# A change to a kernel

A Trainium2 kernel in raw Bass. Each change is traced through the code before it is run; then its result is given, and at the end why.

## The inputs

From the reference program:

~~~python
D_MODEL = 1024
BATCH = 1
SEQ = 2048
DEPTH = 1
DEC_BATCH = 8
DEC_SEQ = 16
PAST_LEN = 256
CHUNK = 64
CONV_WIDTH = 4
RMS_EPS = 1e-6
MIX_WIDTH = D_MODEL
LRU_WIDTH = MIX_WIDTH // 4
LRU_BLOCKS = 4
LRU_BLOCK = LRU_WIDTH // LRU_BLOCKS
LRU_C = 8.0
SSD_INNER = MIX_WIDTH // 4
SSD_HEAD_DIM = 64
SSD_HEADS = SSD_INNER // SSD_HEAD_DIM
SSD_GROUPS = 2
SSD_STATE = 128
SSD_CONV_DIM = SSD_INNER + 2 * SSD_GROUPS * SSD_STATE
GDN_WIDTH = MIX_WIDTH // 4
GDN_HEAD_DIM = 64
GDN_HEADS = GDN_WIDTH // GDN_HEAD_DIM
GDN_CONV_DIM = 3 * GDN_WIDTH
S5_WIDTH = MIX_WIDTH - LRU_WIDTH - SSD_INNER - GDN_WIDTH
S5_GROUP_CH = 16
S5_GROUPS = S5_WIDTH // S5_GROUP_CH
S5_STATE = 64
MEM_TOKENS = 256
MEM_HEADS = 4
MEM_HEAD_DIM = D_MODEL // MEM_HEADS
FFN_HIDDEN = ((8 * D_MODEL + 3 * 256 - 1) // (3 * 256)) * 256
IN_SIZES = (LRU_WIDTH, LRU_WIDTH, SSD_INNER, SSD_CONV_DIM, SSD_HEADS,
            GDN_CONV_DIM, GDN_WIDTH, GDN_HEADS, GDN_HEADS, S5_WIDTH)
IN_COLS = sum(IN_SIZES)
~~~

The reference program's inputs, by name, type and shape:

~~~text
x_prompt: float32 [1, 2048, 1024]
x_sample: float32 [8, 16, 1024]
mem_prompt: float32 [1, 256, 1024]
state_lru_h: float32 [1, 8, 256]
cache_lru_conv: float32 [1, 8, 3, 256]
state_ssd: float32 [1, 8, 4, 64, 128]
cache_ssd_conv: float32 [1, 8, 3, 768]
state_gdn: float32 [1, 8, 4, 64, 64]
cache_gdn_conv: float32 [1, 8, 3, 768]
state_s5_re: float32 [1, 8, 16, 64]
state_s5_im: float32 [1, 8, 16, 64]
cache_mem_k: float32 [1, 8, 256, 4, 256]
cache_mem_v: float32 [1, 8, 256, 4, 256]
norm_mix_g: float32 [1, 1024]
w_in: float32 [1, 1024, 2828]
w_out: float32 [1, 1024, 1024]
lru_conv_w: float32 [1, 4, 256]
lru_conv_b: float32 [1, 256]
lru_w_r: float32 [1, 4, 64, 64]
lru_b_r: float32 [1, 256]
lru_w_i: float32 [1, 4, 64, 64]
lru_b_i: float32 [1, 256]
lru_lambda: float32 [1, 256]
ssd_conv_w: float32 [1, 4, 768]
ssd_conv_b: float32 [1, 768]
ssd_dt_bias: float32 [1, 4]
ssd_a_log: float32 [1, 4]
ssd_d: float32 [1, 4]
ssd_norm_g: float32 [1, 256]
gdn_conv_w: float32 [1, 4, 768]
gdn_dt_bias: float32 [1, 4]
gdn_a_log: float32 [1, 4]
gdn_norm_g: float32 [1, 64]
s5_a_re: float32 [1, 16, 64]
s5_a_im: float32 [1, 16, 64]
s5_log_dt: float32 [1, 16]
s5_b_re: float32 [1, 16, 64, 16]
s5_b_im: float32 [1, 16, 64, 16]
s5_c_re: float32 [1, 16, 16, 64]
s5_c_im: float32 [1, 16, 16, 64]
s5_d: float32 [1, 256]
s5_w_glu: float32 [1, 256, 256]
s5_b_glu: float32 [1, 256]
norm_mem_g: float32 [1, 1024]
norm_cross_g: float32 [1, 1024]
w_cq: float32 [1, 1024, 1024]
w_ck: float32 [1, 1024, 1024]
w_cv: float32 [1, 1024, 1024]
w_co: float32 [1, 1024, 1024]
norm_ffn_g: float32 [1, 1024]
w_ffn_gate: float32 [1, 1024, 2816]
w_ffn_up: float32 [1, 1024, 2816]
w_ffn_down: float32 [1, 2816, 1024]
norm_final_g: float32 [1024]
~~~

## The kernel

This version passes the check below. Parts that the changes do not touch are left out, as marked.

~~~python
from contextlib import ExitStack
import numpy as np
import concourse.bass as bass
from concourse import mybir
F32 = mybir.dt.float32
F32R = mybir.dt.float32r
ACT = mybir.ActivationFunctionType
ALU = mybir.AluOpType
AX_X = mybir.AxisListType.X
P = 128
D = 1024
KD = D // P
# ... lines 13 to 18 left out
HEADS, HD = 4, 256
# ... lines 20 to 24 left out
U_TILES, GATE, CONV, DU = 18, 0, 2, 16
N_CONV = 14
# ... lines 27 to 38 left out
_PAR = [("conv_w", 4 * N_CONV), ("conv_b", N_CONV), ("s5_d", 2), ("b_glu", 2), ("b_r", 2), ("b_i", 2),
# ... lines 40 to 69 left out
        self.eng, self.times, self.counts = eng, times, counts
# ... lines 71 to 85 left out
def program(nc, t):
    ctx = ExitStack()
    with ctx:
# ... lines 89 to 93 left out
        banks = ctx.enter_context(nc.psum_tensor("banks", [P, 8, 512], F32))
# ... lines 95 to 107 left out
        def pcol(name, k=0, n=1):
            return par[:, PAR[name][0] + k:PAR[name][0] + k + n]
# ... lines 110 to 150 left out
        with ExitStack() as st:
# ... lines 152 to 154 left out
            for name, cols in dict(
                    u=U_TILES * 152, cv=N_CONV * P, z=512, sz=512, cur=TS_COLS, lg=8 * P, dec=8 * P, decs=512,
                    tok_x=512, tok_qk=512, tok_v=256, xdt=256, xw=256, xsd=256, sc=512, yo=256, ys=256,
                    ytm=512, sqk=512, n8=16, qkn=512, kb=256, qd=256, wk=256, kd=256, vb=256, chT=8 * P,
                    MT=512, ML=7 * 512, ST=4 * 256, X=512, qkd=512, uu=256, wT=256, delta=256, gz=256,
                    th=512, la=256, lt=256, lb=256, hs=256, gg=256, bre=1024, bim=1024, p1=1024, p2=1024,
                    p3=1024, p4=1024, s5y=256, s5t=256, ych=1024, tmp8=128, tk=8 * 64, decay5=8 * P, c5=4 * 64,
# ... lines 162 to 232 left out
        def load_a(eng, c, slot, src):
# ... lines 234 to 238 left out
            eng.dma_start(a_raw[:], src).then_inc(a_loaded, 16)
        def split_hi_a(eng, c, slot):
# ... lines 241 to 243 left out
            eng.activation(a_hi[slot][:], a_raw[:], ACT.Copy).then_inc(a_hi_s[slot], 1)
# ... lines 245 to 248 left out
        def load_b(eng, c, src):
            c.b_lo.next()
            eng.wait_ge(b_lo_s, c.b_lo.value(1))
            eng.dma_start(b_raw[:], src).then_inc(b_loaded, 16)
        def split_hi_b(eng, c):
# ... lines 254 to 256 left out
            eng.activation(b_hi[:], b_raw[:], ACT.Copy).then_inc(b_hi_s, 1)
# ... lines 258 to 269 left out
        def pe_columns(eng, c, slot, grp, new_h=False):
# ... lines 271 to 458 left out
        def act_norm(eng, c, grp, need, final=False):
            for g, (c0, n) in enumerate(grp):
# ... lines 461 to 471 left out
                eng.activation(rms[:, 0:n], banks[:, 4, 0:n], ACT.Sqrt, bias=eps[:], scale=1.0 / D).then_inc(rms_done, 1)
# ... lines 473 to 475 left out
                for k in range(KD):
                    eng.wait_ge(hf_done, c.hf.next())
                    eng.activation(hh[:, k, c0:c0 + n], hf[:, k % 2, 0:n], ACT.Copy).then_inc(hh_done, 1)
# ... lines 479 to 493 left out
        def act_out_columns(eng, c, slot, grp):
            eng.wait_ge(stage_stored[slot], c.stage_stored[slot].value())
            c.stage_stored[slot].n += 1
            for g, (c0, n) in enumerate(grp):
                for mt in range(2):
                    b = 2 * g + mt
                    bank_in(eng, c, b)
                    eng.activation(stage[slot][:, mt, c0:c0 + n], banks[:, b, 0:n], ACT.Copy).then_inc(free_s[b], 1)
            eng.drain().then_inc(stage_full[slot], 1)
        def act_out_tokens(eng, c, slot, tiles):
# ... lines 504 to 506 left out
            for i in range(tiles):
                bank_in(eng, c, i % 4)
                eng.activation(out[:, i * 256:i * 256 + 256], banks[:, i % 4, 0:256], ACT.Copy).then_inc(free_s[i % 4], 1)
# ... lines 510 to 523 left out
        def act_stage_a(eng, c, p):
# ... lines 525 to 530 left out
            eng.activation(ws_hi[:].rearrange("p k c -> p (k c)"), ws[:], ACT.Copy).then_inc(ws_hi_done, 1)
# ... lines 532 to 541 left out
        def act_attend(eng, c, p, slot, grp):
# ... lines 543 to 545 left out
            def weights(i):
                eng.wait_ge(p_max, c.p_max.next())
                eng.activation(pr[:, i % 2, :], banks[:, 4 + i % 2, 0:MEM], ACT.Exp, bias=soft[:, i % 2, 1:2],
# ... lines 549 to 551 left out
            def turned(i):
                bank_in(eng, c, 6 + i % 2)
                out = pt[:, :, i * P:i * P + P]
                eng.activation(out, banks[:, 6 + i % 2, 0:MEM].rearrange("p (a b) -> p a b", a=2),
                               ACT.Copy).then_inc(free_s[6 + i % 2], 1)
# ... lines 557 to 562 left out
            if sample:
# ... lines 564 to 567 left out
                eng.activation(prs_t[:].rearrange("p a b c -> p (a b c)"), banks[:, 4, 0:SEQS * 2 * SEQ_LEN],
                               ACT.Copy).then_inc(free_s[4], 1)
            eng.drain().then_inc(pt_done, 1)
        def act_stage_b(eng, c, p):
# ... lines 572 to 576 left out
            for g, (c0, n) in enumerate(grp):
                for k in range(KD):
                    eng.activation(hh[:, k, c0:c0 + n], x[:, k, c0:c0 + n], ACT.Copy).then_inc(hh_done, 1)
# ... lines 580 to 585 left out
            for h in range(HEADS):
                for g, (c0, n) in enumerate(grp):
                    for mt in range(2):
                        b = 2 * g + mt
                        bank_in(eng, c, b)
                        eng.activation(q[:, mt, c0:c0 + n], banks[:, b, 0:n], ACT.Copy,
                                       scale=HD ** -0.5).then_inc(free_s[b], 1)
# ... lines 593 to 595 left out
                for g, (c0, n) in enumerate(grp):
                    for e in range(2):
                        b = 2 * g + e
                        bank_in(eng, c, b)
                        eng.activation(g_hi[:, e, c0:c0 + n], banks[:, b, 0:n], ACT.Copy)
# ... lines 601 to 614 left out
            def up():
                for g, (c0, n) in enumerate(grp):
                    eng.wait_ge(up_done, c.up.next())
                    eng.activation(g_hi[:, :, c0:c0 + n], stage[0][:, :, c0:c0 + n], ACT.Copy).then_inc(g_hi_done, 1)
# ... lines 619 to 638 left out
        def dve_norm(eng, c, grp, gain, final=False):
# ... lines 640 to 643 left out
            for g, (c0, n) in enumerate(grp):
# ... lines 645 to 648 left out
                for k in range(KD):
                    if final:
                        eng.scalar_tensor_tensor(x[:, k, c0:c0 + n], x[:, k, c0:c0 + n], pcol(gain, k), rstd[:, 0:n],
# ... lines 652 to 658 left out
                    eng.scalar_tensor_tensor(hf[:, k % 2, 0:n], x[:, k, c0:c0 + n], pcol(gain, k), rstd[:, 0:n],
# ... lines 660 to 698 left out
        def dve_attend(eng, c, p, grp):
# ... lines 700 to 717 left out
            if p == len(PASSES) - 1:
# ... lines 719 to 725 left out
                eng.tensor_tensor(w, s, top.unsqueeze(2).to_broadcast([SEQ_LEN, SEQS, MEM]), ALU.subtract)
# ... lines 727 to 734 left out
                eng.tensor_tensor(w, w, inv.unsqueeze(2).to_broadcast([SEQ_LEN, SEQS, MEM]), ALU.mult)
# ... lines 736 to 829 left out
        def sp_stage_kv(eng, c):
            eng.dma_start(x[:, :, 0:MEM], t["mem_t"]).then_inc(x_loaded, 16)
            def store(n):
# ... lines 833 to 838 left out
                else:
                    j = (n - 4) * 256
                    dst = t["p_mem_v"].rearrange("(t p) e -> p t e", p=P)[:, :, j:j + 256]
                    src = stage[slot][:].rearrange("p a b -> p (a b)")[:, 0:512].rearrange("p (t e) -> p t e", t=2)
                    eng.dma_start(dst, src).then_inc(stage_stored[slot], 16)
# ... lines 844 to 851 left out
        def sp_stage_a(eng, c, p):
# ... lines 853 to 858 left out
            def store(i, slot, tokens=None):
                eng.wait_ge(stage_full[slot], c.stage[slot].next())
                c.stage_stored[slot].n += 1
                if tokens is None:
                    dst = u_dram[:, bass.ds(i * 2, 2), 3 + t0:3 + t0 + n]
                    src = stage[slot][:, :, 0:n]
                else:
                    dst = z_dram[t0:t0 + n, tokens * 256:tokens * 256 + 256].rearrange("(t p) c -> p t c", p=P)
                    src = stage[slot][:].rearrange("p a b -> p (a b)")[:, 0:nt * 256].rearrange("p (t c) -> p t c", t=nt)
                eng.dma_start(dst, src).then_inc(stage_stored[slot], 16)
# ... lines 869 to 878 left out
        def sp_stage_b(eng, c, p):
# ... lines 880 to 882 left out
            eng.wait_ge(ms["y_out"], 1 + 16 * PASSES[p][1])
# ... lines 884 to 906 left out
                    for name in ("k_cache_t", "v_cache"):
                        for s in range(SEQS):
                            c.kvs_used[s % KVS].next()
                            eng.wait_ge(kvs_used[s % KVS], c.kvs_used[s % KVS].value(1))
                            eng.dma_start(kvs[:, s % KVS, :], t[name][h, s]).then_inc(kvs_loaded[s % KVS], 16)
            load_b(eng, c, t["w_b"][4])
            with Loop(eng, ROUNDS - 1, [(x, 1) for x in c.a_lo] + [(c.b_lo, 1)]) as i:
                for s in range(2):
                    load_a(eng, c, s, t["w_a"][bass.ds(i * 2 + (10 + s), 1)].rearrange("a p n -> p (a n)"))
                load_b(eng, c, t["w_b"][bass.ds(i + 5, 1)].rearrange("a p n -> p (a n)"))
            eng.wait_ge(out_ready, p + 1)
            eng.dma_start(t["y_t"][:, :, t0:t0 + n], x[:, :, 0:n]).then_inc(out_stored, 16)
            eng.wait_ge(out_stored, 16 * (p + 1))
        per_chunk = dict(
            u_in=1, z_in=1, turned=3, turned_sb=4, kq=1, kq_dec=2, share=2, share_sb=2, tap0=3, conv=3, sz=1,
# ... lines 922 to 928 stand in the diff
        ms = {k: sem("m_" + k) for k in per_chunk}
        prep_in, tok_pe, tok_act, tok_dve = sem("prep_in"), sem("tok_pe"), sem("tok_act"), sem("tok_dve")
        sample_in = sem("sample_in")
        SAMPLE_LOADS = U_TILES + 5
        SAMPLE_ONLY = ("sel", "stp", "share", "share_sb", "osum")
        finals_stored = sem("finals_stored")
        def v3(ap, a):
            return ap.rearrange("p (a b) -> p a b", a=a)
        def mc(name, j=0, w=None):
            o, n = MIX[name]
            return mixc[:, o + j:o + j + (n if w is None else w)]
        class Chunk:
            def __init__(self, eng, base, i, sample):
                self.eng, self.base, self.i, self.sample = eng, base, i, sample
                self.seqs, self.len = (SEQS, SEQ_LEN) if sample else (1, P)
            def need(self, name, k=1):
                if self.sample and name == "u_in":
                    self.eng.wait_ge(sample_in, 16 * SAMPLE_LOADS)
# ... lines 947 to 953 stand in the diff
                return PROMPT if self.sample else self.i * P + self.base * P
            def window(self, tile, j=3):
                w = self.len + 3
                return u_buf[:, tile, 0:self.seqs * w].rearrange("p (s w) -> p s w", w=w)[:, :, j:j + self.len]
            def by_seq(self, ap):
                return v3(ap, self.seqs)
        u_buf = m["u"][:].rearrange("p (t w) -> p t w", t=U_TILES)
        cv = v3(m["cv"][:], N_CONV)
        cur = m["cur"]
        dec, lg = v3(m["dec"][:], 8), v3(m["lg"][:], 8)
        chT = v3(m["chT"][:], 8)
        bre, bim, p1, p2, p3, p4 = (m[k] for k in ("bre", "bim", "p1", "p2", "p3", "p4"))
        ych = v3(m["ych"][:], 8)
        def tri(pair, transposed, h):
            o = pair * 512 + transposed * 256 + h * P
            return m["ST"][:, o:o + P]
        levels_of = lambda sample: 3 if sample else 6
        GROUPS = ((8, 14), (2, 8), (0, 2))
        def heads(ap, n=4):
            return v3(ap, n)
        def per_head(ap, n, w=64):
            return ap.unsqueeze(2).to_broadcast([P, n, w])
# ... lines 976 to 988 left out
        def pe_chunk(eng, k):
            s_ = k.sample
            k.need("u_in")
            for part in range(2):
                for s in range(8):
                    b = 3 + 2 * part + s // 4
                    last = eng.matmul(k.by_seq(banks[:, b, s % 4 * P:s % 4 * P + P]), mprep[:, part, s, :],
                                      k.window(DU + s // 4), start=True, stop=True)
                last.then_inc(ms["bu"], 1)
            def turn(bank, col, tiles):
                for j, src in enumerate(tiles):
                    last = eng.transpose(banks[:, bank, col + j * P:col + j * P + P], src, mc("ident"))
                return last
            k.need("cs", 1)
            k.need("ych", 0)
            turn(1, 0, [cv[:, j, :] for j in (8, 9, 10, 11)]).then_inc(ms["turned"], 1)
            turn(2, 0, [cv[:, j, :] for j in (12, 13)]).then_inc(ms["turned"], 1)
# ... lines 1006 to 1014 left out
            turn(0, 0, [cv[:, j, :] for j in (2, 3, 4, 5)]).then_inc(ms["turned"], 1)
            k.need("turned_sb", 3)
            for g in range(2):
                last = eng.matmul(banks[:, 2, 256 + g * P:256 + g * P + P], cv[:, 4 + g, :], cv[:, 6 + g, :],
# ... lines 1019 to 1021 left out
            for w, name in enumerate(("w_r", "w_i")):
                for j in range(2):
                    last = eng.matmul(banks[:, 7, (2 * w + j) * P:(2 * w + j + 1) * P], mc(name, j * P, P), cv[:, j, :],
# ... lines 1025 to 1029 left out
            turn(0, 0, [qkn[:, j * P:j * P + P] for j in range(4)]).then_inc(ms["ch"], 1)
            turn(1, 0, [m["kb"][:, 0:P], m["kb"][:, P:256], m["qd"][:, 0:P], m["qd"][:, P:256]]).then_inc(ms["ch"], 1)
            k.need("cht", 2)
            for o, right in ((0, 4), (2, 0)):
                for h in range(4):
                    r = slice(h % 2 * 64, h % 2 * 64 + 64)
                    j = (o + h // 2) * P
                    eng.matmul(banks[:, 5 + h % 2, j:j + P], chT[r, 2 + h // 2, :], chT[r, right + h // 2, :],
                               start=True, stop=True)
            eng.drain().then_inc(ms["kq"], 1)
            k.need("sc")
            k.need("th")
            for h in range(4):
                last = eng.matmul(banks[:, 7, h * 64:h * 64 + 64], m["sc"][:, h * P:h * P + P],
                                  m["xdt"][:, h * 64:h * 64 + 64], start=True, stop=True)
            if s_:
                for g in range(2):
                    for s in range(SEQS):
                        cols = slice(s * SEQ_LEN, (s + 1) * SEQ_LEN)
                        last = eng.matmul(banks[:, 7, 256 + g * P + s * SEQ_LEN:256 + g * P + (s + 1) * SEQ_LEN],
                                          ssd_hs[:, s, g * P:g * P + P], cv[:, 6 + g, cols], start=True, stop=True)
            else:
                for g in range(2):
                    last = eng.matmul(banks[:, 7, 256 + g * P:256 + g * P + P], cv[:, 6 + g, :],
                                      ssd_h[:, g * P:g * P + P], start=True, stop=True)
            last.then_inc(ms["ssdy"], 1)
            top = levels_of(s_)
            k.need("sc")
# ... lines 1058 to 1090 left out
            k.need("xw")
            if not s_:
                for g in range(2):
                    last = eng.matmul(banks[:, 6, g * P:g * P + P], m["tok_x"][:, 256 + g * P:256 + g * P + P],
                                      m["xw"][:, g * P:g * P + P], start=True, stop=True)
                last.then_inc(ms["ssdst"], 1)
            else:
                k.need("share_sb", 1)
                turn(6, 0, [m["yo"][:, 0:P], m["yo"][:, P:256]]).then_inc(ms["share"], 1)
            k.need("xs5")
            k.need("dec_x", 2)
            for j in range(2):
                for n in range(8):
                    s, part = 4 * j + n // 2, n % 2
                    src = (p1, p3)[part]
                    last = eng.matmul(banks[:, 4, j * P:j * P + P], mc(("ct_re", "ct_im")[part], s * P, P),
                                      src[:, s * P:s * P + P], start=n == 0, stop=n == 7)
# ... lines 1108 to 1111 left out
            for h in range(4):
                S = tri(h // 2, 0, h % 2)
                eng.matmul(banks[:, 5, h * 64:h * 64 + 64], S, m["vb"][:, h * 64:h * 64 + 64], start=True, stop=True)
# ... lines 1115 to 1129 left out
            for j in range(2):
                eng.matmul(banks[:, 6, 256 + j * P:256 + j * P + P], chT[:, 6 + j, :], gdn_s[:, j, :],
# ... lines 1132 to 1136 left out
            k.need("yo")
# ... lines 1138 to 1144 left out
        def pe_gdn_sample(eng, k):
            for j in range(2):
                for s in range(SEQS):
# ... lines 1148 to 1150 left out
                    last = eng.matmul(banks[:, 6, out], gdn_ss[:, s, j, :],
                                      chT[:, 6 + j, s * SEQ_LEN:(s + 1) * SEQ_LEN], start=True, stop=True)
# ... lines 1153 to 1163 left out
            k.need("yo")
# ... lines 1165 to 1190 left out
                last.then_inc(ms["ytr"], 1)
        def pe_stage_m(eng, c, p):
            eng.wait_ge(prep_in, 32 * (p + 1))
            pe_tokens_scalars(eng, c, p)
            chunks(eng, c, p, pe_chunk)
        def chunks(eng, c, p, body):
            first, n = PASSES[p][0], prompt_tiles(p)
            eng.wait_ge(prep_in, 32 * (p + 1))
            c.meet()
            with Loop(eng, n, []) as i:
                body(eng, Chunk(eng, first, i, False))
            if p == len(PASSES) - 1:
                c.meet()
                body(eng, Chunk(eng, TILES - 1, None, True))
                c.meet()
# ... lines 1206 to 1218 stand in the diff
                eng.activation(dst[:], src, ACT.Copy).then_inc(ms["bu_sb"], 1)
            k.need("conv", 1)
            eng.activation(cv[:, 8:14, :], cv[:, 8:14, :], ACT.Silu).then_inc(ms["cs"], 1)
            k.need("turned", 1)
            eng.activation(m["tok_qk"][:], banks[:, 1, :], ACT.Copy).then_inc(ms["turned_sb"], 1)
            eng.activation(m["sqk"][:], banks[:, 1, :], ACT.Square).then_inc(ms["turned_sb"], 1)
            k.need("turned", 2)
            eng.activation(m["tok_v"][:], banks[:, 2, 0:256], ACT.Copy).then_inc(ms["turned_sb"], 1)
            k.need("z_in")
            eng.activation(m["sz"][:], m["z"][:], ACT.Silu).then_inc(ms["sz"], 1)
            k.need("conv", 2)
            eng.activation(cv[:, 2:8, :], cv[:, 2:8, :], ACT.Silu).then_inc(ms["cs"], 1)
            k.need("n2")
            eng.activation(m["n8"][:, 0:8], m["n8"][:, 0:8], ACT.Sqrt, bias=eps[:]).then_inc(ms["nr"], 1)
            for b, name, o in ((4, "dec_g", 4), (3, "dec_s", 0)):
                k.need(name)
                eng.activation(dec[:, o:o + 4, :].rearrange("p h t -> p (h t)"), banks[:, b, :],
# ... lines 1236 to 1250 stand in the diff
                    eng.activation(dst[:, j * P:j * P + P], th, f, bias=lru_c[:, o + j:o + j + 1],
                                   scale=lru_c[:, o + j:o + j + 1])
            eng.drain().then_inc(ms["la"], 1)
            def yo():
                if s_:
                    k.need("share", 1)
                else:
                    k.need("ssdy")
                b, o = (6, 0) if s_ else (7, 256)
                for h in range(4):
                    eng.activation(m["yo"][:, h * 64:h * 64 + 64], banks[:, b, o + h * 64:o + h * 64 + 64], ACT.Copy,
                                   scale=cur[:, EGC + h:EGC + h + 1])
                eng.drain().then_inc(ms["yo"], 1)
            for pr_, b in ((0, 0), (1, 2)):
                k.need("tri_t", pr_ + 1)
                eng.activation(m["ST"][:, pr_ * 512 + 256:pr_ * 512 + 512], banks[:, b, 256:512],
                               ACT.Copy).then_inc(ms["tri_t_sb"], 1)
            for lv in range(top):
                for pr_, b in ((0, 0), (1, 2)):
                    k.need(f"x{pr_}", lv + 1)
                    eng.activation(m["X"][:, pr_ * 256:pr_ * 256 + 256], banks[:, b, 0:256],
                                   ACT.Copy).then_inc(ms[f"sx{pr_}"], 1)
                if lv == 0:
                    if s_:
                        k.need("ssdy")
                        eng.activation(m["yo"][:], banks[:, 7, 256:512], ACT.Copy).then_inc(ms["share_sb"], 1)
                    else:
                        yo()
                if lv == 1:
                    k.need("lm")
                    eng.activation(m["lb"][:], m["lb"][:], ACT.Sqrt, scale=0.25).then_inc(ms["lsq"], 1)
            if s_:
                yo()
            k.need("y3")
            for g in range(2):
                eng.activation(m["sqk"][:, g * P:g * P + P], m["ys"][:, g * P:g * P + P], ACT.Square,
                               accum_out=m["n8"][:, g:g + 1])
            eng.drain()
            eng.activation(m["n8"][:, 0:2], m["n8"][:, 0:2], ACT.Sqrt, bias=eps[:], scale=1.0 / P).then_inc(ms["rs"], 1)
            k.need("uw")
            eng.activation(m["uu"][:], banks[:, 5, 0:256], ACT.Copy)
            eng.activation(m["wT"][:], banks[:, 5, 256:512], ACT.Copy)
            eng.drain().then_inc(ms["uw_sb"], 1)
            if s_:
                k.need("share", 2)
# ... lines 1296 to 1304 stand in the diff
            o = m["uu"][:] if s_ else banks[:, 6, 256:512]
            eng.activation(m["sqk"][:, 0:256], o, ACT.Square).then_inc(ms["gsq"], 1)
            k.need("glu")
            for d in range(2):
                eng.activation(m["sqk"][:, 256 + d * P:256 + d * P + P], banks[:, 4, 256 + d * P:256 + d * P + P],
                               ACT.Tanh, bias=half_b[:, 4 + d:5 + d], scale=0.5)
            eng.drain().then_inc(ms["gelu_gate"], 1)
            k.need("ss")
            eng.activation(m["n8"][:, 8:12], m["n8"][:, 8:12], ACT.Sqrt, bias=eps[:], scale=1.0 / 64).then_inc(ms["grs"], 1)
            k.need("y_out", 0)
            for n in range(2):
                k.need("ytr", n + 1)
                eng.activation(ych[:, 2 + 2 * n:4 + 2 * n, :], v3(banks[:, n, 0:256], 2), ACT.Copy).then_inc(ms["ych"], 1)
            k.need("lruy")
            k.need("s5done")
            k.need("ych", 2)
            eng.dma_start(y_dram[:, :, bass.ds(k.first_token(), P)], ych).then_inc(ms["y_out"], 16)
        def act_stage_m(eng, c, p):
# ... lines 1323 to 1326 left out
            eng.activation(v3(tk[:, 4 * 64:4 * 64 + n * 4], n), raw12[:, 0:n, 8:12], ACT.Tanh, scale=0.5)
# ... lines 1328 to 1335 left out
        def dve_tokens_scalars(eng, p):
# ... lines 1337 to 1339 left out
            x8, na, e, sp, th, z, z2, acc = (tk[:, j * 64:j * 64 + w] for j in range(8))
            th = tk[:, 4 * 64:4 * 64 + n * 4]
            eng.tensor_tensor(v3(x8, n), raw12[:, 0:n, 0:8], pcol("bias8", 0, 8).unsqueeze(1).to_broadcast([P, n, 8]), ALU.add)
# ... lines 1343 to 1362 left out
            eng.tensor_tensor(tsc[:, 0:n, G8:G8 + 8], sp3, nea8[:].unsqueeze(1).to_broadcast([P, n, 8]), ALU.mult)
            eng.tensor_tensor(v3(m["tmp8"][:, 0:w], n), sp3, nea8[:].unsqueeze(1).to_broadcast([P, n, 8]), ALU.mult)
            eng.tensor_copy(tsc[:, 0:n, DT:DT + 4], sp3[:, :, 0:4])
            eng.tensor_scalar(tsc[:, 0:n, BETA:BETA + 4], v3(th, n), 0.5, 0.5, ALU.mult, ALU.add)
            if npr < n:
# ... lines 1368 to 1370 left out
                eng.tensor_tensor(v3(m["tmp8"][:, 64:128], SEQS), mc("seqsel").unsqueeze(2).to_broadcast([P, SEQS, 8]),
                                  g.unsqueeze(1).to_broadcast([P, SEQS, 8]), ALU.mult)
# ... lines 1373 to 1380 left out
        def v4(k, ap):
            return ap.rearrange("p (t s l) -> p t s l", t=8, s=k.seqs)
        def rotation(k, part):
            tab = mprep[:, 2 + part, :, 0:k.len]
            return tab.unsqueeze(2).to_broadcast([P, 8, k.seqs, k.len])
        def dve_chunk(eng, k):
            s_, top = k.sample, levels_of(k.sample)
            tt, stt = eng.tensor_tensor, eng.scalar_tensor_tensor
            s5_state = s5_xs if s_ else s5_x[:].unsqueeze(3)
# ... lines 1390 to 1392 left out
            k.need("u_in")
            def conv(n):
                k.need("tap0", n + 1)
                for tap in (1, 2, 3):
                    for j in range(*GROUPS[n]):
                        out = k.by_seq(cv[:, j, :])
                        last = stt(out, k.window(CONV + j, tap), pcol("conv_w", tap * N_CONV + j), out, ALU.mult, ALU.add)
# ... lines 1400 to 1405 left out
            k.need("turned_sb", 2)
            eng.tensor_reduce(m["n8"][:, 0:8], v3(m["sqk"][:], 8), AX_X, ALU.add).then_inc(ms["n2"], 1)
            k.need("bu_sb", 2)
            tt(v4(k, p1[:]), v4(k, bre[:]), rotation(k, 0), ALU.mult)
            tt(v4(k, p3[:]), v4(k, bim[:]), rotation(k, 0), ALU.mult)
            for part in range(2):
                tt(v3(c5[:, part * 64:part * 64 + 8 * k.seqs], 8), s5_state[:, part],
                   mag[:].unsqueeze(2).to_broadcast([P, 8, k.seqs]), ALU.mult)
            k.need("nr")
            eng.reciprocal(m["n8"][:, 0:8], m["n8"][:, 0:8])
            eng.drain()
            eng.tensor_scalar(m["n8"][:, 0:4], m["n8"][:, 0:4], 0.125, None, ALU.mult)
            eng.drain()
            k.need("turned_sb", 1)
            k.need("turned_sb", 3)
# ... lines 1421 to 1431 stand in the diff
            tt(p1[:], p1[:], p2[:], ALU.add)
            tt(p3[:], p3[:], p4[:], ALU.subtract)
            if s_:
                eng.memset(v4(k, decay5[:])[:, :, :, 0:1], 0.0)
            eng.drain()
            for part, src in enumerate((p1, p3)):
                first = v4(k, src[:])[:, :, :, 0]
                tt(first, first, v3(c5[:, part * 64:part * 64 + 8 * k.seqs], 8), ALU.add)
            k.need("turned_sb", 4)
            tt(heads(m["xdt"][:]), heads(m["tok_x"][:, 0:256]), per_head(cur[:, DT:DT + 4], 4), ALU.mult)
            k.need("dec_m", 2)
            k.need("score")
            for g in range(2):
                tt(v3(m["sc"][:, g * 256:g * 256 + 256], 2), dec[:, 2 * g:2 * g + 2, :],
                   banks[:, 2, 256 + g * P:256 + g * P + P].unsqueeze(1).to_broadcast([P, 2, P]), ALU.mult)
            eng.drain().then_inc(ms["sc"], 1)
# ... lines 1448 to 1455 left out
            for pr_ in range(2):
                o = slice(pr_ * 256, pr_ * 256 + 256)
                tt(v3(m["ST"][:, pr_ * 512:pr_ * 512 + 256], 2), mc("ident").unsqueeze(1).to_broadcast([P, 2, P]), v3(m["ML"][:, o], 2),
                   ALU.subtract).then_inc(ms[f"ss{pr_}"], 1)
            tt(heads(m["xw"][:]), heads(m["xdt"][:]), per_head(cur[:, EGE:EGE + 4], 4), ALU.mult).then_inc(ms["xw"], 1)
            k.need("la")
            tt(m["lb"][:], m["la"][:], m["la"][:], ALU.mult)
            eng.drain()
            stt(m["lb"][:], m["lb"][:], 1.0, m["lt"][:], ALU.add, ALU.mult).then_inc(ms["lm"], 1)
            def ssd_y():
                k.need("ssdy")
                k.need("yo")
                k.need("xsd")
                k.need("sz")
                ys = m["ys"][:]
                tt(ys, banks[:, 7, 0:256], m["yo"][:], ALU.add)
                eng.drain()
                tt(ys, ys, m["xsd"][:], ALU.add)
                eng.drain()
# ... lines 1475 to 1485 stand in the diff
                    eng.drain()
                    k.need("lsq")
                    tt(m["lt"][:], m["lt"][:], m["lb"][:], ALU.mult)
                    eng.drain()
                    for j in range(2):
                        for s in range(k.seqs):
                            w = slice(j * P + s * k.len, j * P + (s + 1) * k.len)
                            first = lru_hs[:, j, s:s + 1] if s_ else lru_h[:, j:j + 1]
                            eng.tensor_tensor_scan(m["hs"][:, w], m["la"][:, w], m["lt"][:, w], first, ALU.mult, ALU.add)
                    eng.drain()
                    dst = lru_hs if s_ else lru_h[:].unsqueeze(2)
                    eng.tensor_copy(dst, m["hs"][:].rearrange("p (t s l) -> p t s l", t=2, s=k.seqs)[:, :, :, k.len - 1])
                if lv == 3:
                    ssd_y()
                for pr_, b in ((0, 1), (1, 3)):
                    k.need(f"y{pr_}", lv + 1)
                    w = 512 if lv < top - 1 else 256
                    o = slice(pr_ * 512, pr_ * 512 + w)
                    tt(m["ST"][:, o], m["ST"][:, o], banks[:, b, 0:w], ALU.subtract).then_inc(ms[f"ss{pr_}"], 1)
            k.need("rot_q")
            tt(p1[:], p1[:], p2[:], ALU.subtract)
            tt(p3[:], p3[:], p4[:], ALU.add)
            eng.drain().then_inc(ms["xs5"], 1)
            for part, src in enumerate((p1, p3)):
                eng.tensor_copy(s5_state[:, part], v4(k, src[:])[:, :, :, k.len - 1])
            if s_:
                ssd_y()
            if not s_:
                k.need("ssdst")
                for h in range(4):
# ... lines 1516 to 1525 stand in the diff
            if s_:
                tt(m["delta"][:], uu[:], banks[:, 0, 0:256], ALU.subtract)
                eng.drain()
                eng.tensor_copy(uu[:], banks[:, 0, 256:512])
                eng.drain().then_inc(ms["delta"], 1)
            else:
                tt(m["delta"][:], uu[:], banks[:, 3, 256:512], ALU.subtract).then_inc(ms["delta"], 1)
            k.need("rs")
            eng.reciprocal(m["n8"][:, 0:2], m["n8"][:, 0:2])
            eng.drain()
            for g in range(2):
                o = slice(g * P, g * P + P)
                stt(m["ytm"][:, o], m["ys"][:, o], m["n8"][:, g:g + 1], mc("ssd_norm", g * P, P), ALU.mult, ALU.mult)
            eng.drain().then_inc(ms["ytm"], 1)
            k.need("gg")
            k.need("y_out", 0)
            tt(ych[:, 0:2, :].rearrange("p a t -> p (a t)"), m["hs"][:], m["gg"][:], ALU.mult).then_inc(ms["lruy"], 1)
# ... lines 1543 to 1546 left out
            eng.tensor_reduce(m["n8"][:, 8:12], heads(m["sqk"][:, 0:256]), AX_X, ALU.add).then_inc(ms["ss"], 1)
            def gdn_state(j, state, total):
                for half in range(2):
                    r = slice(half * 64, half * 64 + 64)
                    h = 2 * j + half
                    stt(state[r, j, r], state[r, j, r], total[r, 4 + h:5 + h],
# ... lines 1553 to 1562 left out
            tt(heads(m["yo"][:]), heads(o), per_head(m["n8"][:, 8:12], 4), ALU.mult)
            eng.drain()
            k.need("gz")
            tt(m["ytm"][:, 256:512], m["yo"][:], m["gz"][:], ALU.mult).then_inc(ms["ytm"], 1)
            if s_:
                for s in range(SEQS):
# ... lines 1569 to 1572 left out
                    eng.tensor_scalar(m["qd"][:], m["xw"][:], sel, None, ALU.mult)
# ... lines 1574 to 1577 left out
                    for h in range(4):
                        o = slice(h * 64, h * 64 + 64)
                        stt(ssd_hs[:, s, o], ssd_hs[:, s, o], etotb[:, s, h:h + 1],
                            banks[:, 7, 256 + h * 64:256 + h * 64 + 64], ALU.mult, ALU.add)
                    eng.drain()
                tails = u_buf[:, CONV:CONV + N_CONV, 0:SEQS * (SEQ_LEN + 3)].rearrange("p t (s w) -> p t s w", s=SEQS)
                eng.tensor_copy(m["tail"][:].rearrange("p (t s w) -> p t s w", t=N_CONV, s=SEQS), tails[:, :, :, SEQ_LEN:])
        def s5_gate(eng, k):
            k.need("gelu_gate", 2)
            g = m["sqk"][:, 256:512]
            eng.tensor_scalar(g, g, 0.5, 0.5, ALU.mult, ALU.add)
            eng.drain()
            eng.tensor_tensor(ych[:, 6:8, :].rearrange("p a t -> p (a t)"), m["s5t"][:], g, ALU.mult).then_inc(ms["s5done"], 1)
        def dve_stage_m(eng, c, p):
            dve_tokens_scalars(eng, p)
            eng.wait_ge(prep_in, 32 * (p + 1))
            eng.tensor_scalar(mc("ct_im"), mc("ct_im"), -1.0, None, ALU.mult)
            eng.tensor_copy(v3(m["decay5"][:], 8), mag[:].unsqueeze(2).to_broadcast([P, 8, P]))
            eng.drain()
            eng.memset(v3(m["decay5"][:], 8)[:, :, 0:1], 0.0)
            chunks(eng, c, p, dve_chunk)
# ... lines 1599 to 1604 stand in the diff
            for h in range(1, 8):
                eng.tensor_scalar(lg[:, h, :], later, cur[:, G8 + h:G8 + h + 1], None, ALU.mult)
            eng.drain().then_inc(ms["lg"], 1)
            k.need("bu_sb", 2)
            tt(v4(k, p2[:]), v4(k, bim[:]), rotation(k, 1), ALU.mult)
            tt(v4(k, p4[:]), v4(k, bre[:]), rotation(k, 1), ALU.mult)
            eng.drain().then_inc(ms["rot_p"], 1)
            k.need("dec_x", 1)
            mask = mc("Us" if s_ else "U").unsqueeze(1).to_broadcast([P, 4, P])
            strict = mc("stricts" if s_ else "strict").unsqueeze(1).to_broadcast([P, 4, P])
            tt(dec[:, 4:8, :], dec[:, 4:8, :], mask, ALU.mult)
            eng.drain()
            tt(v3(m["decs"][:], 4), dec[:, 4:8, :], strict, ALU.mult)
            eng.drain().then_inc(ms["dec_m"], 1)
            k.need("dec_x", 2)
            tt(dec[:, 0:4, :], dec[:, 0:4, :], mask, ALU.mult).then_inc(ms["dec_m"], 1)
            k.need("kq_dec", 1)
            for b in range(levels_of(s_) + 1):
                lm = mc("levels", b * P, P).unsqueeze(1).to_broadcast([P, 4, P])
                tt(v3(m["ML"][:, b * 512:b * 512 + 512], 4), v3(m["MT"][:], 4), lm, ALU.mult).then_inc(ms["ml"], 1)
# ... lines 1625 to 1641 stand in the diff
                halo = u_buf[:, CONV:CONV + N_CONV, 0:SEQS * (SEQ_LEN + 3)].rearrange("p t (s w) -> p (t s) w", s=SEQS)
                eng.dma_start(halo[:, :, 0:3], t["conv_caches"]).then_inc(sample_in, 16)
                for name in ("ssd_hs", "gdn_ss", "s5_xs", "lru_hs"):
                    eng.dma_start(m[name][:], t[name]).then_inc(sample_in, 16)
            else:
                eng.dma_start(u_buf[:, :, 0:P + 3], u_dram[:, :, bass.ds(t0, P + 3)]).then_inc(ms["u_in"], 16)
            eng.dma_start(m["z"][:], z_dram[bass.ds(t0, P), :]).then_inc(ms["z_in"], 16)
        def sp_stage_m(eng, c, p):
            eng.dma_start(mixc[:], t["mixc"]).then_inc(prep_in, 16)
            eng.dma_start(mprep[:].rearrange("p a b c -> p (a b c)"), prep_dram).then_inc(prep_in, 16)
            chunks(eng, c, p, sp_chunk)
            if p == len(PASSES) - 1:
                outs = [("p_ssd", ssd_h[:]), ("p_gdn", gdn_s[:].rearrange("p a b -> p (a b)")),
                        ("p_s5", s5_x[:].rearrange("p a b -> p (a b)")), ("p_lru", lru_h[:]),
                        ("p_tail", u_dram[:, CONV:CONV + N_CONV, PROMPT:PROMPT + 3]),
                        ("s_tail", m["tail"][:]), ("s_ssd", m["ssd_hs"][:]), ("s_gdn", m["gdn_ss"][:]),
                        ("s_s5", m["s5_xs"][:]), ("s_lru", m["lru_hs"][:])]
                for name, src in outs:
                    eng.dma_start(t[name], src).then_inc(finals_stored, 16)
# ... lines 1661 to 1664 left out
        def act_setup(eng, c):
            eng.wait_ge(par_loaded, 16 * 4)
            eng.activation(w_step, ldt, ACT.Exp)
            eng.activation(sm[:, 2:4], pcol("lam", 0, 2), ACT.Abs)
            eng.drain()
            eng.activation(sm[:, 4:6], sm[:, 2:4], ACT.Exp, scale=-1.0)
            eng.activation(nea8[:], pcol("alog8", 0, 8), ACT.Exp)
# ... lines 1672 to 1677 left out
            eng.activation(w_half, w_r, ACT.Sin, scale=0.5)
            eng.drain().then_inc(setup_act, 1)
            bank_in(eng, c, 3)
            eng.activation(prep_flat[:, 0:2048], banks[:, 0:4, :].rearrange("p b c -> p (b c)"), ACT.Copy).then_inc(setup_act, 1)
# ... lines 1682 to 1688 left out
        def exp_exact(eng, out, src):
            n, r, e = ex[:, 0], ex[:, 1], ex[:, 2]
            eng.tensor_scalar(n, src, float(1 / np.log(2)), ROUND_MAGIC, ALU.mult, ALU.add)
# ... lines 1692 to 1696 left out
            eng.scalar_tensor_tensor(r, n, -LN2_HI, src, ALU.mult, ALU.add)
# ... lines 1698 to 1705 left out
            eng.drain()
            eng.tensor_tensor(e, e, r, ALU.mult)
            eng.tensor_scalar(exi[:], n, 127.0, 8388608.0, ALU.add, ALU.mult)
            eng.drain()
            eng.tensor_scalar(e, e, 1.0, None, ALU.add)
            eng.drain()
            eng.tensor_tensor(out, e, exi[:].bitcast(F32), ALU.mult)
        def dve_setup(eng):
            tt, ts, stt = eng.tensor_tensor, eng.tensor_scalar, eng.scalar_tensor_tensor
            eng.memset(ones[:], 1.0)
            eng.memset(eps[:], EPS)
            eng.memset(ssd_h[:], 0.0)
            eng.memset(gdn_s[:], 0.0)
            eng.memset(s5_x[:], 0.0)
            eng.memset(lru_h[:], 0.0)
# ... lines 1721 to 1727 stand in the diff
            eng.drain()
            tt(w_t1, are, w_step, ALU.mult).then_inc(setup_dve, 1)
            tt(w_ang, aim, w_step, ALU.mult)
            eng.drain()
            ts(w_k, w_ang, float(1 / (2 * np.pi)), ROUND_MAGIC, ALU.mult, ALU.add)
            eng.drain()
            ts(w_k, w_k, ROUND_MAGIC, None, ALU.subtract)
            eng.drain()
            stt(w_r, w_k, -TWO_PI_HI, w_ang, ALU.mult, ALU.add)
            eng.drain()
            stt(w_r, w_k, -TWO_PI_MID, w_r, ALU.mult, ALU.add)
            eng.drain()
            stt(w_r, w_k, -float(TWO_PI_LO), w_r, ALU.mult, ALU.add)
            eng.drain().then_inc(setup_dve, 1)
            tt(w_t2, are, are, ALU.mult)
# ... lines 1743 to 1759 left out
            ts(sm[:, 0:2], pcol("lam", 0, 2), -1.0, 0.0, ALU.mult, ALU.max)
            eng.drain()
            stt(sm[:, 0:2], acc, 2.0, sm[:, 0:2], ALU.mult, ALU.add)
# ... lines 1763 to 1765 left out
            for j, name in enumerate(("b_r", "b_i", "b_glu")):
                ts(half_b[:, 2 * j:2 * j + 2], pcol(name, 0, 2), 0.5, None, ALU.mult)
# ... lines 1768 to 1792 left out
            fr, fi = (f.unsqueeze(2).to_broadcast([P, 8, P]) for f in (w_fr, w_fi))
# ... lines 1794 to 1807 left out
            while n < P:
                cn = cos[:, :, n - 1:n].to_broadcast([P, 8, n])
                sn = sin[:, :, n - 1:n].to_broadcast([P, 8, n])
# ... lines 1811 to 1912 left out
def lay_out(a):
# ... lines 1914 to 1946 left out
    for part in ("re", "im"):
        c = np.zeros((P, 8, P), f)
        for g in range(16):
            ch = g * 16 % P
            c[g % 2 * 64:g % 2 * 64 + 64, g // 2, ch:ch + 16] = a["s5_c_" + part][0][g].T
# ... lines 1952 to 1965 left out
    conv_w = np.concatenate([a["lru_conv_w"][0], a["ssd_conv_w"][0], a["gdn_conv_w"][0]], axis=1)
    conv_b = np.concatenate([a["lru_conv_b"][0], a["ssd_conv_b"][0], np.zeros(768, f)])
    o["par"] = fill(PAR, dict(
        conv_w=np.concatenate([by_channel(conv_w[j]) for j in range(4)], axis=1), conv_b=by_channel(conv_b),
        s5_d=by_channel(a["s5_d"][0]), b_glu=by_channel(a["s5_b_glu"][0]), b_r=by_channel(a["lru_b_r"][0]),
# ... lines 1971 to 1979 left out
    for part, name in enumerate(("s5_b_re", "s5_b_im")):
        for g in range(16):
            ch = g * 16 % P
            s5b[g % 2 * 64:g % 2 * 64 + 64, part, g // 2, ch:ch + 16] = a[name][0][g]
# ... lines 1984 to 2022 left out
    t.update((name, nc.dram_tensor(name, shape, F32, kind="ExternalOutput").ap()) for name, shape in OUTPUTS.items())
# ... lines 2024 to 2026 left out
~~~

## The check

Each version is built for the chip and then run in the instruction-level simulator with its race detector on. The run must end, and the outputs must be finite and agree with the reference within bounds. A version can fail by a data race, a semaphore race, a deadlock, NaN or inf, wrong values, a read of memory that it has not written, or a refusal by the build. The simulator fills memory that was never written with NaN and refuses most reads of bytes that still belong to an earlier tile.

## Change 1, to the kernel above

~~~diff
--- before.py
+++ after.py
@@ -922,7 +922,7 @@
             bu=2, bu_sb=2, cs=2,
             lg=1, dec_g=1, dec_s=1, dec_x=2, dec_m=2, score=1,
             gates=1, th=1, n2=1, nr=1, scaled=1, ch=2, cht=2, ml=7, cur=1,
-            rot_p=1, sc=1, ssdy=1, yo=1, xw=1, ssdst=1, xsd=1, la=1, lm=1, lsq=1, gg=1,
+            rot_p=1, sc=1, ssdy=1, yo=1, xw=1, ssdst=1, xsd=2, la=1, lm=1, lsq=1, gg=1,
             xs5=1, s5yb=1, s5ys=1, gelu_gate=2, glu=1, uw=1, uw_sb=1, ws_b=1, delta=1, ob=1, gst=1,
             rot_z=1, rot_q=1, y3=1, ss=1, rs=1, gz=1, gsq=1, grs=1, ytm=2, ytr=2, ych=2, y_out=1, s5done=1,
             lruy=1, osum=1, sel=8, stp=8, x0=6, x1=6, y0=6, y1=6, tri_t=2, sx0=6, sx1=6, ss0=7, ss1=7, tri_t_sb=2)
@@ -947,7 +947,7 @@
                     return
                 n, unit = per_chunk[name], 16 if name in ("u_in", "z_in", "y_out") else 1
                 v = (k if name in SAMPLE_ONLY else self.base * n + k) * unit
-                if name in ("y_out", "lruy", "ych"):
+                if name in ("y_out", "gg", "xsd", "ych"):
                     v += 1
                 self.eng.wait_ge(ms[name], v if self.i is None else self.i * (n * unit) + v)
             def first_token(self):
@@ -1206,13 +1206,6 @@
         def act_chunk(eng, k):
             s_ = k.sample
             top = levels_of(s_)
-            k.need("u_in")
-            for grp in GROUPS:
-                for j in range(*grp):
-                    w = pcol("conv_w", j)
-                    last = eng.activation(k.by_seq(cv[:, j, :]), k.window(CONV + j, 0), ACT.Identity,
-                                          bias=pcol("conv_b", j), scale=w)
-                last.then_inc(ms["tap0"], 1)
             for part, dst in enumerate((bre, bim)):
                 k.need("bu", part + 1)
                 src = banks[:, 3 + 2 * part:5 + 2 * part, :].rearrange("p b c -> p (b c)")
@@ -1236,15 +1229,18 @@
                                ACT.Exp).then_inc(ms["dec_x"], 1)
             k.need("turned", 3)
             eng.activation(m["tok_x"][:], banks[:, 0, :], ACT.Copy).then_inc(ms["turned_sb"], 1)
+            for b in range(2):
+                k.need("ch", b + 1)
+                eng.activation(chT[:, 4 * b:4 * b + 4, :].rearrange("p a t -> p (a t)"), banks[:, b, :],
+                               ACT.Copy).then_inc(ms["cht"], 1)
+            for j in range(2):
+                eng.activation(k.by_seq(m["gg"][:, j * P:j * P + P]), k.window(GATE + j), ACT.Gelu_apprx_tanh)
             k.need("gates")
             for j in range(4):
                 eng.activation(m["th"][:, j * P:j * P + P], banks[:, 7, j * P:j * P + P], ACT.Tanh,
                                bias=half_b[:, j:j + 1], scale=0.5)
             eng.drain().then_inc(ms["th"], 1)
-            for b in range(2):
-                k.need("ch", b + 1)
-                eng.activation(chT[:, 4 * b:4 * b + 4, :].rearrange("p a t -> p (a t)"), banks[:, b, :],
-                               ACT.Copy).then_inc(ms["cht"], 1)
+            eng.drain().then_inc(ms["gg"], 1)
             for j in range(2):
                 th = m["th"][:, j * P:j * P + P]
                 for dst, o, f in ((m["la"], 0, ACT.Exp), (m["lt"], 2, ACT.Tanh)):
@@ -1296,9 +1292,6 @@
                 eng.activation(m["X"][:, 0:256], banks[:, 3, 256:512], ACT.Copy)
                 eng.activation(m["X"][:, 256:512], banks[:, 6, 256:512], ACT.Copy)
                 eng.drain().then_inc(ms["share_sb"], 1)
-            eng.activation(k.by_seq(m["gg"][:, 0:P]), k.window(GATE), ACT.Gelu_apprx_tanh)
-            eng.activation(k.by_seq(m["gg"][:, P:256]), k.window(GATE + 1), ACT.Gelu_apprx_tanh)
-            eng.drain().then_inc(ms["gg"], 1)
             k.need("s5ys")
             eng.activation(m["s5t"][:], m["s5y"][:], ACT.Gelu_apprx_tanh).then_inc(ms["gelu_gate"], 1)
             k.need("osum" if s_ else "ob")
@@ -1421,11 +1414,11 @@
             qkn = m["qkn"]
             tt(v3(qkn[:], 8), v3(m["tok_qk"][:], 8), per_head(m["n8"][:, 0:8], 8), ALU.mult)
             beta, egc = cur[:, BETA:BETA + 4], cur[:, EGC + 4:EGC + 8]
-            tt(heads(m["vb"][:]), heads(m["tok_v"][:]), per_head(beta, 4), ALU.mult)
             eng.drain()
             tt(heads(m["kb"][:]), heads(qkn[:, 256:512]), per_head(beta, 4), ALU.mult)
             tt(heads(m["qd"][:]), heads(qkn[:, 0:256]), per_head(egc, 4), ALU.mult)
             eng.drain().then_inc(ms["scaled"], 1)
+            tt(heads(m["vb"][:]), heads(m["tok_v"][:]), per_head(beta, 4), ALU.mult)
             tt(heads(m["kd"][:]), heads(qkn[:, 256:512]), per_head(cur[:, EGE + 4:EGE + 8], 4), ALU.mult)
             tt(heads(m["wk"][:]), heads(m["kb"][:]), per_head(egc, 4), ALU.mult)
             k.need("rot_p")
@@ -1475,11 +1468,12 @@
                 tt(ys, ys, m["sz"][:, 0:256], ALU.mult).then_inc(ms["y3"], 1)
             for lv in range(top):
                 if lv == 0:
+                    eng.drain()
+                    stt(m["lt"][:], m["th"][:, 256:512], 1.0, cv[:, 0:2, :].rearrange("p a t -> p (a t)"), ALU.add, ALU.mult)
                     for part, src, dst in ((0, p1, bre), (1, p3, bim)):
                         eng.tensor_tensor_scan(dst[:], decay5[:], src[:], 0.0, ALU.mult, ALU.add)
                     eng.drain().then_inc(ms["rot_z"], 1)
                 if lv == 1:
-                    stt(m["lt"][:], m["th"][:, 256:512], 1.0, cv[:, 0:2, :].rearrange("p a t -> p (a t)"), ALU.add, ALU.mult)
                     tt(v4(k, p1[:]), v4(k, bre[:]), rotation(k, 0), ALU.mult)
                     tt(v4(k, p3[:]), v4(k, bim[:]), rotation(k, 0), ALU.mult)
                 if lv == 2:
@@ -1516,10 +1510,8 @@
                     o = slice(h * 64, h * 64 + 64)
                     stt(ssd_h[:, o], ssd_h[:, o], cur[:, ETOT + h:ETOT + h + 1], banks[:, 6, o], ALU.mult, ALU.add)
             k.need("s5yb")
-            for j in range(2):
-                stt(k.by_seq(m["s5y"][:, j * P:j * P + P]), k.window(DU + j), pcol("s5_d", j),
-                    k.by_seq(banks[:, 4, j * P:j * P + P]), ALU.mult, ALU.add)
-            eng.drain().then_inc(ms["s5ys"], 1)
+            k.need("xsd", 2)
+            tt(m["s5y"][:], m["s5y"][:], banks[:, 4, 0:256], ALU.add).then_inc(ms["s5ys"], 1)
             k.need("uw_sb")
             k.need("ws_b")
             uu = m["uu"]
@@ -1599,6 +1591,15 @@
         def pool_chunk(eng, k):
             s_ = k.sample
             tt = eng.tensor_tensor
+            k.need("u_in")
+            for grp in GROUPS:
+                for j in range(*grp):
+                    out, src = k.by_seq(cv[:, j, :]), k.window(CONV + j, 0)
+                    if j == GROUPS[0][0]:
+                        tt(out, src, pcol("conv_w", j).unsqueeze(2).to_broadcast([P, k.seqs, k.len]), ALU.mult)
+                    else:
+                        last = eng.tensor_scalar(out, src, pcol("conv_w", j), pcol("conv_b", j), ALU.mult, ALU.add)
+                last.then_inc(ms["tap0"], 1)
             k.need("cur")
             later = mc("Ls" if s_ else "L")
             tt(lg[:, 0, :], later, cur[:, G8:G8 + 1].to_broadcast([P, P]), ALU.mult)
@@ -1625,17 +1626,23 @@
                 if b == 2:
                     k.need("turned_sb", 4)
                     tt(m["xsd"][:], m["tok_x"][:, 0:256], mc("ssd_d"), ALU.mult).then_inc(ms["xsd"], 1)
+                    for j in range(2):
+                        last = tt(k.by_seq(m["s5y"][:, j * P:j * P + P]), k.window(DU + j),
+                                  pcol("s5_d", j).unsqueeze(2).to_broadcast([P, k.seqs, k.len]), ALU.mult)
+                    last.then_inc(ms["xsd"], 1)
             k.need("rot_z")
             tt(v4(k, p2[:]), v4(k, bim[:]), rotation(k, 1), ALU.mult)
             tt(v4(k, p4[:]), v4(k, bre[:]), rotation(k, 1), ALU.mult)
             eng.drain().then_inc(ms["rot_q"], 1)
             k.need("sz")
             tt(m["gz"][:], m["sz"][:, 256:512], mc("gdn_norm"), ALU.mult).then_inc(ms["gz"], 1)
+            k.need("ssdy")
         def pool_stage_m(eng, c, p):
             chunks(eng, c, p, pool_chunk)
         def sp_chunk(eng, k):
             t0 = k.first_token()
-            k.need("lruy", 0)
+            k.need("gg", 0)
+            k.need("xsd", 0)
             if k.sample:
                 for tile in range(U_TILES):
                     eng.dma_start(k.window(tile), k.by_seq(u_dram[:, tile, 3 + t0:3 + t0 + P])).then_inc(sample_in, 16)
@@ -1721,7 +1728,7 @@
             eng.memset(zero3[:], 0.0)
             for s in free_s:
                 eng.sem_inc(s, 1)
-            for name in ("y_out", "lruy", "ych"):
+            for name in ("y_out", "gg", "xsd", "ych"):
                 eng.sem_inc(ms[name], 1)
             eng.wait_ge(setup_act, 1)
             exp_exact(eng, w_step, ldt)
~~~

### Trace

1. Hunks in order.
   - `per_chunk`: `xsd` goes from 1 to 2.
   - `need`: the +1 list becomes `y_out, gg, xsd, ych`; `lruy` leaves it.
   - `act_chunk` start: the u_in wait and the tap0 activations are removed.
   - `act_chunk` middle: the two `chT` copies and gg move ahead of th; the gg increment follows the th drain.
   - `act_chunk` late: the old gg block goes.
   - DVE: the `vb` product moves after `scaled`.
   - DVE: the `lt` product moves from lv 1 to lv 0, after a drain.
   - DVE s5y: becomes one add of bank 4 after `need("xsd", 2)`.
   - Pool: gains u_in, tap0, the s5y products and a final `need("ssdy")`.
   - SP: waits for gg 0 and xsd 0 instead of lruy 0.
   - Setup: seeds gg and xsd instead of lruy.

2. Counts. With seed 1, gg after chunk i stands at 1+(i+1), and xsd at 1+2(i+1).
   - SP, first trip: gg >= 1 and xsd >= 1, met by the seeds alone, since both engines' increments follow u_in, which SP has not issued.
   - SP, i=1: gg >= 2, xsd >= 3, the whole of chunk 0. SP, i=5: gg >= 6, xsd >= 11.
   - DVE `need("xsd")` at i=0 wants 2, the first Pool increment; `need("xsd", 2)` wants 3; `need("gg")` wants 2.
   - `need("lruy")` in ACT wants i+1 without a seed, one increment per chunk.
   - The sample uses base TILES-1 with the same formula. All agree.

3. Is tap0 on Pool legal and right? `eng.tensor_scalar(out, src, pcol("conv_w", j), pcol("conv_b", j), ALU.mult, ALU.add)` has two fp32 [P,1] scalars and SBUF operands only, so no PSUM rule applies. For j == 8 the `tt` uses [P,1] unsqueezed to [P,1,1] and broadcast to [P, seqs, len], matching `k.window`. It drops the bias. `conv_b` is 256 lru channels, then 768 ssd channels, then `np.zeros(768, f)`: 1024 channels fill tiles 0 to 7, so tiles 8 to 13 have zero bias. The value is unchanged.

4. Does `last.then_inc(ms["tap0"], 1)` cover all six, or two, tiles of its group? Each Q7 core takes its own share of instruction N before N+1, and completion needs all eight cores, as the Trainium skill's GPSIMD page states; so completion of the last covers the earlier ones. The same page warns of reading another core's partitions in the next Pool instruction; here every instruction reads the same partitions it writes, and none reads the previous output. DVE waits `k.need("tap0", n + 1)` with n = 0, 1, 2.

5. Pool now writes `cv` of chunk i+1. Could it overwrite data still read in chunk i?
   - PE reads cv in the transposes, score and gates, and last, in the printed lines, in the ssdy matmuls. Pool ends with `k.need("ssdy")`; PE matmuls finish in program order.
   - DVE reads cv[:, 0:2] in the `lt` product, now before `eng.drain().then_inc(ms["rot_z"], 1)`, and Pool waits for rot_z. Had it stayed at lv 1, nothing would have ordered it.
   - ACT's Silu passes over cv precede the PE uses.
   The WAR side is closed.

6. The `lt` move itself. ACT writes `lt` as a Tanh result before la; DVE has `k.need("la")`, uses lt in `stt(m["lb"][:], ..., m["lt"][:], ...).then_inc(ms["lm"], 1)`, then the new drain separates that read from the overwrite. `th` was drained before la. Later `tt(m["lt"][:], m["lt"][:], m["lb"][:], ALU.mult)` comes after the rot_z drain and lsq. ACT's lv 1 Sqrt touches only `lb`. Correct order.

7. SP may now reload `u_buf` in the middle of chunk i. Who still reads it?
   - PE `bu` matmuls: ACT waits for bu before all later work, hence before gg.
   - ACT GATE windows: covered by the drain that increments gg.
   - DVE taps: gg follows `need("gates")`; gates multiplies cv[:, 0:2], the group conv(2) finishes. The PE wait sits in left-out lines 1019 to 1021; its data requires conv 3.
   - Pool tap0 and s5y windows: the second xsd increment follows both in Pool order.
   - `z`: ACT's sz read is before gg.
   - The sample's `tails` read has no later load.
   No reader remains unordered.

8. With u_in arriving early, the old gate (lruy) no longer holds back PE. It can issue `bu` of chunk i+1 into banks 3 to 6 as soon as its own chunk i ends with ytr. Are those banks still being read?
   - Bank 3: `delta` on DVE, before ytm.
   - Bank 4: s5y on DVE, and ACT's glu Tanh, which precedes grs; DVE's last ytm multiplies a value scaled by `n8[:, 8:12]`, which follows grs.
   - Bank 5: uu and wT on ACT, before uw_sb.
   - Bank 6: ssdst on DVE; the Square of `o` on ACT before ss; the DVE product from `o` before the last ytm.
   ytr 2 needs ytm 2, whose wait is in left-out lines but whose operand is `ytm[:, 256:512]`. The state update `gdn_state` is called in lines 1553 to 1562, ahead of that product in DVE order. Banks 0 and 1 have `k.need("ych", 0)`. No collision shows.

9. ACT lost its own u_in wait. The GATE windows follow `k.need("ch", b + 1)`, from PE, which passed u_in first; the u_in semaphore means all data landed. `gg` was last read by DVE's lruy product, and ACT waits for lruy at the end of each chunk. `bre`/`bim` of the next chunk are likewise written after that wait, and DVE passed rot_q by then.

10. Could ch before gates deadlock? PE issues the gates matmuls before the `ch` transposes. Those depend on DVE `scaled`, which needs cur, nr, turned_sb 3; none depends on th or on la. Then PE waits cht 2, kq, sc, th. ACT issues cht, then th. Pool: u_in, tap0, cur, lg and onward; xsd 2 precedes its rot_z wait, and DVE asks for xsd 2 only after rot_q. ssdy needs sc and th, neither behind Pool's end. With sample levels 3, `range(4)` still reaches b == 2. No cycle.

11. s5y and vb. Pool writes s5y in chunk i+1 after waits on that chunk's dec_x from ACT, which follows ACT's old s5y read. `tt(m["s5y"][:], m["s5y"][:], banks[:, 4, 0:256], ALU.add)` has one PSUM input, as the PSUM page requires, and columns j*P match the old views. ACT waits on that instruction's own completion. `vb` is finished before DVE's later `eng.drain().then_inc(ms["sc"], 1)`, and PE waits for sc before its vb matmul. It reads tok_v after turned_sb 3.

12. Semaphore overlap: SP issues load i+2 only after gg and xsd of i+1, by when PE, DVE and Pool have passed u_in of i+1 and ACT has passed z_in. A wait cannot be met by a foreign load.

13. Weighing: no fault follows from the printed lines. The riskiest new access is Pool's early write of cv in the next chunk, closed by the final `k.need("ssdy")` together with the `lt` product ahead of rot_z. Next comes the early bu write into bank 4, held by the glu, grs, ytm, ytr chain. Residual doubt lies in left-out waits. The forecast is a pass.

Verdict before the run: it passes the check (chance of passing: 82 in 100).

### Result

The version passed the check.

## Why change 1 passed

A near version failed with a data race:

~~~text
RaceCondition: Single-core race (core 0)
WRITE(m_lt_sb107) without proper synchronization with prior op READ(m_lt_sb107) which is DVE instruction #312, but this WRITE is only synchronized with DVE instructions through #311.
Prior Instruction I-14589 : DVE TensorScalarPtr out=[dt.float32@m_lb_sb108_set:[[256, 128], [1, 256]]] in=[dt.float32@m_lb_sb108_set:[[256, 128], [1, 256]], 1, dt.float32@m_lt_sb107_set:[[256, 128], [1, 256]]] op0=AluOpType.add reverse0=False op1=AluOpType.mult reverse1=False apply_transpose=False is_tensor_scalar_addr=False is_scalar_tensor_tensor=True is_tensor_tensor_scan=False negate_second_output=False  update:S[m_lm]++1
[cut]
~~~

From that version to this one:

~~~diff
--- before.py
+++ after.py
@@ -1469,4 +1469,5 @@
             for lv in range(top):
                 if lv == 0:
+                    eng.drain()
                     stt(m["lt"][:], m["th"][:, 256:512], 1.0, cv[:, 0:2, :].rearrange("p a t -> p (a t)"), ALU.add, ALU.mult)
                     for part, src, dst in ((0, p1, bre), (1, p3, bim)):
~~~

The weak place is the reuse of `lt` on the Vector engine. ACT fills it, DVE reads it in `stt(m["lb"][:], m["lb"][:], 1.0, m["lt"][:], ALU.add, ALU.mult).then_inc(ms["lm"], 1)`, and DVE then overwrites it with the `th`, `cv` product. In the kernel before the change that overwrite stood in `if lv == 1:`, after the `eng.drain().then_inc(ms["rot_z"], 1)` of level 0, and that drain kept them apart. The change moves the overwrite to the head of level 0, next to the reader, since `ssd_y` is only defined between them. The new `eng.drain()` in front of it takes over the protection.

The near version differs by that one line. Its message names the reader, I-14589 with inputs `m_lb` and `m_lt` and update `S[m_lm]++1`, as DVE instruction #312, and says the write of `m_lt` is synchronized only through #311. The writer is not printed; likely it is the moved product. The rule, from the message: on the Vector engine an overwrite needs a recorded completion of the prior read, and queue order does not supply it. The Vector page measures only read-after-write here, so harm on a chip is not settled.

The move also puts the `cv[:, 0:2]` read before `rot_z`, for which Pool waits before its next chunk.

The trace in hindsight. The forecast was right. Step 6 decided it: it saw that "the new drain separates that read from the overwrite", the pair of the near version's message. One detail of step 10 is false: PE does not wait for kq, it increments it itself in `eng.drain().then_inc(ms["kq"], 1)`; its waits there are cht 2, sc and th, so the finding of no cycle stands. Recounted: SP waits at i=5 are gg 6 and xsd 11; 256 + 768 bias channels fill tiles 0 to 7.

Steps 7 and 8 rested partly on left-out lines, among them the PE wait before the gates matmuls, the wait before ytr, and the place of the `gdn_state` call. The pass shows no race there in the run simulated. Step 5's claim about the product left at lv 1 is not run. Step 13 ranked `cv` first and gave the product's move, but not the drain, as its guard.

To carry over. When a Vector overwrite is moved up beside an earlier reader of the same buffer, check which drain stood between them before and whether one still stands there.
